# A change to a kernel

A Trainium2 kernel in raw Bass. Each change is traced through the code before it is run; then its result is given, and at the end why.

## The inputs

From the reference program:

~~~python
D_MODEL = 1024
BATCH = 1
SEQ = 2048
DEPTH = 1
D_MIX = D_MODEL
D_A = D_MIX // 4
D_B = D_MIX // 4
D_C = D_MIX // 2
A_HEADS = 4
A_HEAD_DIM = D_A // A_HEADS
SGU_CHUNK = 128
CONV_WIDTH = 31
C_HEADS = 4
C_HEAD_DIM = D_C // C_HEADS
HGRN_CHUNK = 64
LN_EPS = 1e-5
DEEPNORM_ALPHA = (2 * DEPTH) ** 0.25
DEEPNORM_BETA = (8 * DEPTH) ** -0.25
SPLIT_SIZES = (D_A, D_A, D_A, D_B, D_B, D_B, D_C, D_C, D_C, D_C)
D_IN = 3 * D_A + 3 * D_B + 4 * D_C
_first_inputs = first_inputs
_narrow_inputs = first_inputs
D_MIX_2 = D_MODEL
POOL_WINDOWS = (2, 4, 8, 16)
N_POOL_GROUPS = len(POOL_WINDOWS)
POOL_WIDTH = D_MIX_2 // 4
POOL_GROUP = POOL_WIDTH // N_POOL_GROUPS
DIFF_WIDTH = D_MIX_2 // 2
DIFF_HEAD_DIM = 64
DIFF_HEADS = DIFF_WIDTH // (2 * DIFF_HEAD_DIM)
SB_WIDTH = D_MIX_2 - POOL_WIDTH - DIFF_WIDTH
SB_HEAD_DIM = 64
SB_HEADS = SB_WIDTH // SB_HEAD_DIM
D_IN_2 = POOL_WIDTH + 3 * DIFF_WIDTH + 3 * SB_WIDTH
D_FF = -(-(8 * D_MODEL) // (3 * 256)) * 256
Q_BLOCK = 128
def setup_inputs(seed=0):
    out = dict(first_inputs(seed))
    for name, value in second_inputs(seed + 1).items():
        if name != "x":
            out[name + "_2"] = value
    return out
def setup_inputs(seed=0):
    import zlib
    import numpy as np
    out = dict(_drawn_inputs(seed))
    spreads = {}
    factors = {'lam_q2_2': 64.0, 'lam_k2_2': 64.0}
    for name, (base, spread) in spreads.items():
        noise = np.random.default_rng([zlib.crc32(name.encode()), seed]).standard_normal(out[name].shape)
        drawn = base * np.exp(spread * noise) if base else spread * noise
        out[name] = __import__('jax').numpy.asarray(drawn.astype(out[name].dtype))
    for name, factor in factors.items():
        out[name] = (out[name] * factor).astype(out[name].dtype)
    return out
~~~

## The kernel

This version passes the check below. Parts that the changes do not touch are left out, as marked.

~~~python
from contextlib import ExitStack
import concourse.bass as bass
from concourse import mybir
import numpy as np
ACT = mybir.ActivationFunctionType
ALU = mybir.AluOpType
AX = mybir.AxisListType
F32 = mybir.dt.float32
F32R = mybir.dt.float32r
BF16 = mybir.dt.bfloat16
I32 = mybir.dt.int32
S, D, T, F = 2048, 1024, 1024, 2816
# ... lines 13 to 31 left out
class Done:
    __slots__ = ("q", "fn", "waits", "used", "val", "dma")
    @property
    def sem(self):
        return self.dma[0] if self.dma else self.q.sem
    def value(self):
        return self.dma[1] if self.dma else self.val
def flat(waits):
    for w in waits:
        if w is None:
            continue
        if isinstance(w, (list, tuple)):
            yield from flat(w)
        else:
            yield w
class Queue:
    def __init__(self, sem):
        self.sem, self.ops = sem, []
    def __call__(self, fn, *waits):
        o = Done()
        o.q, o.fn, o.waits, o.used, o.val, o.dma = self, fn, list(flat(waits)), False, 0, None
        for w in o.waits:
# ... lines 54 to 56 left out
    def last(self):
        for o in reversed(self.ops):
            if not o.dma:
                return o
        return None
# ... lines 62 to 67 left out
    def emit(self, e):
        seen = {}
        for o in self.ops:
            need = {}
            for w in o.waits:
                k = id(w.sem)
                if k not in need or need[k][1] < w.value():
                    need[k] = (w.sem, w.value())
            for k, (sem, v) in need.items():
                if seen.get(k, 0) < v:
                    e.wait_ge(sem, v)
# ... lines 79 to 82 left out
            if o.dma:
                ins.then_inc(o.dma[0], 16)
            elif o.used:
                ins.then_inc(self.sem, 1)
class Slot:
    def __init__(self, ap=None, sem=None):
        self.ap, self.free, self.sem, self.n = ap, [], sem, 0
def take(slot):
    while slot.free is None:
        yield "blocked"
    w, slot.free = slot.free, None
    return w
def grab(slot):
    assert slot.free is not None
    w, slot.free = slot.free, None
    return w
def build(nc, xt, xr, w1, wo1, w2, wo2, wgu, wd, rep, par, sgu_t, lam, masks, rows, out):
    ctx = ExitStack()
    sem = lambda name: ctx.enter_context(nc.semaphore(name))
    sb = lambda name, shape, off, dt=F32: nc.alloc_sbuf_tensor_at(name, [128] + shape, dt, offset=off)
    PE, ACTQ, DVE, POOL, SP = (Queue(sem(n)) for n in ("s_pe", "s_act", "s_dve", "s_pool", "s_sp"))
    C0 = 1152
    off = C0
    R0 = C0 + 10752
# ... lines 107 to 131 left out
    SS = const("ss", [16])
    NB = const("nb", [12, 2, 2])
# ... lines 134 to 136 left out
    US = const("us", [2, 16])
# ... lines 138 to 140 left out
    RING = 3
    RH = sb("ring_hi", [RING, 1024], R0, F32R)
    RL = sb("ring_lo", [RING, 1024], R0 + 12288, F32R)
    RAW = sb("ring_raw", [3, 1024], R0 + 24576)
    A0 = R0 + 36864
    B0 = A0 + 65536
    W0 = B0 + 65536
    AH = sb("a_hi", [8, 1024], A0, F32R)
    AL = sb("a_lo", [8, 1024], A0 + 32768, F32R)
    BH = sb("b_hi", [8, 1024], B0, F32R)
    BL = sb("b_lo", [8, 1024], B0 + 32768, F32R)
# ... lines 152 to 158 left out
    SCT = sb("sct", [8, 128], B0)
    KT = sb("kt", [8, 128], B0 + 4096)
    TB = sb("tb", [1024], B0 + 32768)
    SBUF = sb("sstate", [8, 128], B0 + 32768 + 4096)
    HC = [sb(f"hc{i}", [1054], B0 + 20480 + 4224 * i) for i in range(2)]
    CT = sb("ct", [8, 256], B0 + 32768 + 20480)
    CS = sb("cs", [512], B0 + 32768 + 28672)
    CY = sb("cy", [512], B0 + 32768 + 30720)
    ACC = [sb(f"acc{i}", [1024], B0 + 8192 + 4096 * i) for i in range(2)]
    BG = [sb(f"bg{i}", [1024], B0 + 32768 + 8192 + 4096 * i) for i in range(2)]
    XR = sb("xres", [8, 1024], W0)
    HT1 = [sb(f"htmp{i}", [1024], o) for i, o in enumerate((W0 + 32768, A0, A0 + 32768))]
    REP = [sb(f"rep{i}", [1024], W0 + 36864 + 4096 * i) for i in range(3)]
    SH = [sb(f"sh{i}", [1024], A0 + 8192 + 8192 * i, F32R) for i in range(3)]
    SL = [sb(f"sl{i}", [1024], A0 + 12288 + 8192 * i, F32R) for i in range(3)]
    VST = sb("vst", [2, 8, 128], A0 + 40960)
    PX = [sb(f"px{i}", [1039], A0 + 49152 + 4160 * i) for i in range(3)]
    UB = (W0, B0)
    UK = [sb(f"uk{i}", [2, 2048], UB[i], F32R) for i in range(2)]
    UV = [sb(f"uv{i}", [16, 128], UB[i] + 16384) for i in range(2)]
    UQ = [sb(f"uq{i}", [2, 2, 512], (W0 + 24576, R0)[i], F32R) for i in range(2)]
    ROWB_B = [sb(f"rowb{i}", [2048], (B0 + 57344, W0 + 32768, W0 + 40960)[i]) for i in range(3)]
    ROWA_B = [sb(f"rowa{i}", [2048], B0 + 24576 + 8192 * i) for i in range(4)]
    ROWA_A = [sb(f"rowc{i}", [1024], B0 + 24576 + 4096 * i) for i in range(RA)]
    ROWB_A = [sb(f"rowd{i}", [1024], W0 + 32768 + 4096 * i) for i in range(4)]
    ORAW = [sb(f"oraw{i}", [8, 128], R0 + 8192 + 4096 * i) for i in range(2)]
    ATS = [sb(f"ats{i}", [512], R0 + 16384 + 2048 * i) for i in range(4)]
    wo_at = [[W0, W0 + 8192, B0 + 49152, W0 + 24576, W0 + 16384, B0 + 40960, B0 + 24576, B0 + 32768],
             [W0, W0 + 8192, W0 + 24576, W0 + 16384] + [B0 + 24576 + 8192 * i for i in range(4)]]
    WO = [[(sb(f"wo_h{hf}{k}", [1024], o, F32R), sb(f"wo_l{hf}{k}", [1024], o + 4096, F32R))
           for k, o in enumerate(at)] for hf, at in enumerate(wo_at)]
# ... lines 190 to 204 stand in the diff
    ONES = sb("ones", [128], W0 + 8192)
    RW = sb("rw", [512], W0 + 9216)
    LJ = sb("lj", [64], W0 + 12288)
    SM = sb("sm", [32], W0 + 13312)
    PSALL = ctx.enter_context(nc.psum_tensor("ps", [128, 4096], F32))
    PS = [PSALL[:, 512 * i:512 * i + 512] for i in range(8)]
    BK = [Slot(PS[i]) for i in range(8)]
    x1s = nc.dram_tensor("x1_scr", [16, 128, 1024], F32, kind="Internal").ap()
    ksc = nc.dram_tensor("k_scr", [6, 2, 128, 2048], F32, kind="Internal").ap()
    qsc = nc.dram_tensor("q_scr", [6, 2, 128, 1024], F32, kind="Internal").ap()
    vsc = nc.dram_tensor("v_scr", [6, 128, 16, 128], F32, kind="Internal").ap()
    dsems = {}
    def dma(q, key, dst, src, *waits):
        if key not in dsems:
            dsems[key] = [sem("d_" + key), 0, None]
        d = dsems[key]
        o = q(lambda e: e.dma_start(dst, src), d[2], *waits)
        d[1] += 16
        o.dma = (d[0], d[1])
        d[2] = o
        return o
    def engines():
        return [q.last() for q in (PE, ACTQ, DVE, POOL) if q.last()]
    def fence():
        return [q.last() for q in (PE, ACTQ, DVE, POOL) if q.last()] + [d[2] for d in dsems.values()]
    f32 = lambda ap: ap.bitcast(F32)
    act = lambda o, i, func, *w, **kw: ACTQ(lambda e: e.activation(o, i, func, **kw), *w)
    copy = lambda o, i, *w, **kw: act(o, i, ACT.Copy, *w, **kw)
    tt = lambda q, o, a, b, op, *w: q(lambda e: e.tensor_tensor(o, a, b, op=op), *w)
    ts = lambda q, o, a, s1, s2, op0, op1, *w: (
        q(lambda e: e.tensor_scalar(o, a, s1, s2, op0=op0, op1=op1), *w) if op1 is not None
# ... lines 236 to 238 left out
    mm = lambda o, l, r, start, stop, *w: PE(lambda e: e.matmul(o, l, r, start=start, stop=stop), *w)
    tr = lambda o, i, *w: PE(lambda e: e.transpose(o, i, IDF[0:i.shape[0], 0:i.shape[0]]), *w)
    def split(src, hi, lo, he, le, *waits):
        if he == "pool":
            a = ts(POOL, hi, src, 1.0, 0.0, ALU.mult, ALU.add, *waits)
        elif he == "act":
            a = copy(hi, src, *waits)
        else:
            a = ts(DVE, hi, src, 1.0, 0.0, ALU.mult, ALU.add, *waits)
        b = tt(POOL if le == "pool" else DVE, lo, src, f32(hi), ALU.subtract, a, *waits)
        return [a, b]
    def products(o, pairs, *waits, begin=True, end=True):
        n = len(pairs)
        for i, (ah, al, bh, bl, w) in enumerate(pairs):
            mm(o, ah, bh, begin and i == 0, False, w, *(waits if i == 0 else ()))
            mm(o, ah, bl, False, False)
            t = mm(o, al, bh, False, end and i == n - 1)
        return t
    def rsqrt(o, a, mul, eps, *waits):
        n = a.shape[1]
# ... lines 259 to 285 stand in the diff
            j["slot"], (hi, lo), waits = s, s.ap, grab(s)
            ptr["ring"] += 1
        else:
            g = j["gate"]() if j["gate"] else []
# ... lines 290 to 308 stand in the diff
            if not split_next():
                yield "blocked"
# ... lines 311 to 325 stand in the diff
            for p in range(parts):
# ... lines 327 to 334 stand in the diff
        nb = 0
        for name in ORDER2:
            for p in range(2 if name[1] == "v" else 1):
                job(f"w2{hf}{name}{p}", w2[nb])
                nb += 1
# ... lines 340 to 350 stand in the diff
    POOL(lambda e: e.memset(PH[:, :, :], 0.0))
    t_init = POOL(lambda e: e.memset(STATE[:, :, :], 0.0))
    gates["x0"] = []
    for _ in range(11):
        split_next()
    t_par = dma(ACTQ, "par", PT[:, :], par)
    t_sgu = dma(ACTQ, "sgu", WT[:, :, :], sgu_t.rearrange("p (h t) -> p h t", h=4))
    t_msk = dma(ACTQ, "msk", TMPC[:, :], masks)
    t_lam = dma(ACTQ, "lam", LAMT[:, :, :], lam.rearrange("p (h t) -> p h t", h=4))
    t_row = dma(ACTQ, "row", ROWT[0:1, :], rows)
    pre = {}
    def late():
        for _ in range(12):
            yield
        t_wt = POOL(lambda e: e.affine_select(WT[:, :, :], WT[:, :, :], [[0, 4], [1, 128]], ALU.is_ge, 0.0,
                                              base=0, channel_multiplier=-1), t_sgu)
# ... lines 367 to 371 left out
        t = tt(DVE, sg[0], pc("hg_lb"), pc("hg_lb"), ALU.subtract, t_par)
        t = act(sg[1], sg[0], ACT.Exp, t)
        t = DVE(lambda e: e.reciprocal(sg[2], sg[1]), t)
        t = tt(DVE, sg[3], sg[1], sg[2], ALU.mult, t)
        t = tt(DVE, LB[:, :], sg[3], sg[3], ALU.subtract, t)
        t_lb = ts(DVE, OML[:, :], LB[:, :], -1.0, 1.0, ALU.mult, ALU.add, t)
        a = stt(LJ[:, :], LAMT[:, 0, :], 1.0, LAMT[:, 1, :], ALU.mult, ALU.mult, t_lam, accum_out=SM[:, 24:25])
        b = stt(LJ[:, :], LAMT[:, 2, :], 1.0, LAMT[:, 3, :], ALU.mult, ALU.mult, a, accum_out=SM[:, 25:26])
        t = act(SM[:, 26:28], SM[:, 24:26], ACT.Exp, a, b)
        t = tt(DVE, SM[:, 28:29], SM[:, 26:27], SM[:, 27:28], ALU.subtract, t)
        t_nlam = ts(DVE, NLAM[:, :], SM[:, 28:29], 0.2, -1.0, ALU.add, ALU.mult, t)
        for _ in range(4):
# ... lines 384 to 394 left out
        BK[7].free, BK[6].free = [t], [t_b2]
        pre.update(idb=t_idb, mc=t_mc, ms=t_ms, dg=t_dg, lb=t_lb, nlam=t_nlam, b2=t_b2, wt=t_wt)
        pre["all"] = engines()
        yield
    def run(*threads):
        live = [[g, w] for g, w in threads]
        idle = 0
        while live:
# ... lines 403 to 414 left out
            assert idle < 40, "threads wait for each other"
    def first(hf, wbuf, wfree, ydone):
# ... lines 417 to 426 left out
        outs = [dsems[f"out{t}"][2] for t in (6, 7)] + [POOL.last()] if hf else []
        gts = Slot()
        gts.free = list(wfree) + outs
# ... lines 430 to 435 left out
        def feature(*names):
            for c in range(2):
                cs = slice(512 * c, 512 * c + 512)
                for name in names:
                    blk = yield from get(f"w1{hf}{name}0", 2 if name == names[-1] else 0)
                    wh, wl = blk["hl"]
# ... lines 442 to 458 left out
        def pair(name, dst, func, w0):
            b0 = yield from get(f"w1{hf}{name}0")
            b1 = yield from get(f"w1{hf}{name}1", 1)
            toks = []
            for tp in range(4):
                b, w = yield from bank()
                for s in range(2):
                    ti = 2 * tp + s
                    tc_ = slice(128 * ti, 128 * ti + 128)
# ... lines 468 to 487 left out
        def evac1(name, c, b, t):
            cs = slice(512 * c, 512 * c + 512)
# ... lines 490 to 541 left out
        def until(key, n=2):
            while len(ev.get(key, [])) < n:
                yield "blocked"
        def hgrn():
# ... lines 546 to 551 left out
            for h in range(4):
# ... lines 553 to 559 left out
                rdy = [t_k] + ev[f"q{h}"]
# ... lines 561 to 680 left out
                for g in range(2):
# ... lines 682 to 686 left out
                    cs = slice(512 * g, 512 * g + 512)
# ... lines 688 to 697 left out
                for g in range(2):
                    cs = slice(512 * g, 512 * g + 512)
# ... lines 700 to 716 left out
        def conv():
            hs, last, taps = [None, None], [None, None], [0, 0]
# ... lines 719 to 763 left out
            for i in range(2):
                for c in range(2):
# ... lines 766 to 770 left out
                    cs = slice(512 * c, 512 * c + 512)
# ... lines 772 to 777 left out
        def sgu():
# ... lines 779 to 791 left out
            for g in range(2):
                cs = slice(512 * g, 512 * g + 512)
# ... lines 794 to 936 left out
        at = dict(tile=0, a=0, b=0, turn=0)
# ... lines 938 to 972 left out
    def second(hf, hT, started, env):
# ... lines 974 to 976 left out
        vst, px, ns = Slot(), Slot(), [0]
# ... lines 978 to 989 left out
        def feature(names):
            at = {}
            for c in range(2):
                cs = slice(512 * c, 512 * c + 512)
                for name in names:
                    blk = yield from get(f"w2{hf}{name}0")
                    wh, wl = blk["hl"]
# ... lines 997 to 1018 left out
                    hi = copy(sh[:, cs], PS[b][:, :], t, ev[name, "w"])
                    lo = tt(DVE, sl[:, cs], PS[b][:, :], f32(sh[:, cs]), ALU.subtract, hi, ev[name, "w"])
# ... lines 1021 to 1033 left out
        def pair(name):
            b0 = yield from get(f"w2{hf}{name}0")
            b1 = yield from get(f"w2{hf}{name}1", 1)
            vw = yield from take(vst)
            es = []
            for tp in range(4):
                h = yield from hw((2 * tp, 2 * tp + 1))
                b, w = yield from bank()
                for s in range(2):
                    ti = 2 * tp + s
                    tc_ = slice(128 * ti, 128 * ti + 128)
# ... lines 1045 to 1076 left out
        def until(key, n=2):
            while len(ev.get(key, [])) < n:
                yield "blocked"
        def pool():
            for j in range(2):
# ... lines 1082 to 1085 left out
                rdy = [h] + ev[f"u{j}"]
                ph = ts(POOL, PH[:, j, :], e[:, 1024:1039], 1.0, 0.0, ALU.mult, ALU.add, rdy)
                t2 = tt(DVE, a[:, 0:1038], e[:, 0:1038], e[:, 1:1039], ALU.add, rdy, pw)
                if j == 0:
                    t4 = tt(DVE, b[64:128, 0:1036], a[64:128, 0:1036], a[64:128, 2:1038], ALU.add, t2, pw)
                    o0, o1, w0, w1_ = 14, 12, 2, 4
                    td = [t2, t4]
                else:
                    t4 = tt(DVE, b[:, 0:1036], a[:, 0:1036], a[:, 2:1038], ALU.add, t2, pw)
# ... lines 1095 to 1098 left out
                parts = []
# ... lines 1100 to 1113 left out
                for c in range(2):
# ... lines 1115 to 1118 left out
                    cs = slice(512 * c, 512 * c + 512)
# ... lines 1120 to 1128 left out
    def attention(hf, env):
# ... lines 1130 to 1133 left out
        loaded, qloaded = {}, {}
# ... lines 1135 to 1166 left out
        ROWA, ROWB = (ROWA_A, ROWB_A) if hf == 0 else (ROWA_B, ROWB_B)
        NA, NR = len(ROWA), len(ROWB)
# ... lines 1169 to 1180 left out
        def qk(st, r, b):
# ... lines 1182 to 1189 left out
            for c in range(0, wd_, 512):
                ww = min(512, wd_ - c)
                o = PSALL[:, 512 * j + c:512 * j + c + ww]
                ks = slice(1024 * b + c, 1024 * b + c + ww)
# ... lines 1194 to 1209 left out
        def score_units(st, fd):
            n, x = st["n"], st["x"]
            nblk = -(-n // 8)
            ra, rb = ROWA[x % NA], ROWB[x % NR]
# ... lines 1214 to 1225 left out
            def unit(r, b):
                t, src, sl, bk = qk(st, r, b)
                row, rf = ((ra, rowa[x % NA]), (rb, rowb[x % NR]))[r]
                e = DVE(lambda e_: e_.tensor_scalar(row[:, sl], src, -0.125, None, op0=ALU.mult, op1=ALU.min,
                                                    accum_out=NB[:, p, r, b:b + 1]), t, rf, fd, used.get(x - 12))
# ... lines 1231 to 1246 left out
        def combine(st, fd):
            x, L = st["x"], 128 * st["n"]
            ra, rb = ROWA[x % NA][:, 0:L], ROWB[x % NR][:, 0:L]
# ... lines 1250 to 1258 left out
        def stick(st):
            x, L = st["x"], 128 * st["n"]
            ra, rb = ROWA[x % NA], ROWB[x % NR]
# ... lines 1262 to 1292 left out
        def valued(fd):
            st, g, m, e, si = waiting.pop(0)
# ... lines 1295 to 1309 left out
            c1 = copy(ORAW[u % 2][:, i, vz], PS[b][:, vz], p, st["rl"], used.get(("oraw", u % 2, i // 4)), fd, scale=rl)
# ... lines 1311 to 1320 left out
        def value_units(st, fd):
            def unit(g):
                transposed(st, g, fd)
                while len(waiting) > 2:
                    valued(fd)
            return [lambda g=g: unit(g) for g in range(-(-st["n"] // 4))]
        def norm(st, g, fd):
# ... lines 1328 to 1334 left out
            c2 = act(ATS[si][:, :], ORAW[x][:, ts_, :].rearrange("p n v -> p (n v)"), ACT.Square,
                     used["ss", u, g], used.get(("ats", si)), fd)
            c3 = DVE(lambda e: e.tensor_reduce(US[:, x, ms], ATS[si][:, :].rearrange("p (n b) -> p n b", b=w),
# ... lines 1338 to 1344 left out
            def flip():
# ... lines 1346 to 1349 left out
                cs = slice(512 * g, 512 * g + 512)
                h_ = copy(AH[:, st["mt"], cs], PS[b][:, :], t, env["dense2d"], scale=g_)
# ... lines 1352 to 1357 left out
        def attend():
# ... lines 1359 to 1361 left out
            for s in ring:
                fd += yield from take(s)
            kbuf[1].free = list(env["dense2"])
            vbuf[1].free = list(env["dense2"])
            uqs[1].free = list(fd)
            N = len(steps)
            for x in range(N + LV):
                now[0] = x
                st = steps[x] if x < N else None
                mid = steps[x - 1] if 0 < x <= N else None
                old = steps[x - LV] if x >= LV else None
                if st:
                    while (st["u"], "k") not in loaded or (st["u"], st["i"] // 4) not in qloaded:
                        yield "blocked"
                A = score_units(st, fd) if st else []
                B = value_units(old, fd) if old else []
                order = [((k + 0.0) / len(A), 0, f) for k, f in enumerate(A)]
                order += [((k + 0.5) / len(B), 1, f) for k, f in enumerate(B)]
                if mid and mid["kind"] == "d":
                    order.append((-0.1, 2, lambda: exps(mid, 1, fd)))
                    order.append((0.3, 2, lambda: exps(mid, 0, fd)))
                    order.append((0.8, 2, lambda: combine(mid, fd)))
                elif mid:
                    order.append((-0.1, 2, lambda: stick(mid)))
                for _, _, f in sorted(order, key=lambda o: o[:2]):
                    f()
                    yield
                while tail and tail[0][0] <= x:
                    tail.pop(0)[1]()
                    yield
                while settle and settle[0][0] <= x:
                    _, k, v = settle.pop(0)
# ... lines 1394 to 1400 stand in the diff
                yield
                while settle:
                    _, k, v = settle.pop(0)
                    env["mix"][k] = v
                if len(tail) > 1:
                    tail.pop(0)[1]()
            env["attn"] = engines()
            for _ in range(8):
                yield
                while settle:
                    _, k, v = settle.pop(0)
                    env["mix"][k] = v
            for _, f in tail:
                f()
            for _, k, v in settle:
                env["mix"][k] = v
            for s in ring:
                s.free = engines()
# ... lines 1419 to 1487 stand in the diff
                bl.append(j)
            for t in range(8):
                tc_ = slice(128 * t, 128 * t + 128)
                for n in range(2):
# ... lines 1492 to 1502 stand in the diff
                    xacc[t][n] = [e]
                    BK[b].free = [e]
                if g == 10:
                    norm(t)
                    if t % 2:
                        last(t - 1)
                    if hf == 0 and t > 0 and ptr["split"] < where["w11glu10"]:
                        split_next()
                    if t and t % 2 == 0:
                        last(t - 1)
                if t % 2:
# ... lines 1514 to 1525 stand in the diff
            x = XR2[t][:, :]
            if t % 2:
                a = copy(x, x, fin[t], xacc[t], scale=RS[:, t:t + 1])
                a = tt(POOL, x, x, FG[:, :], ALU.mult, a, fin["fg"])
# ... lines 1530 to 1543 stand in the diff
        env = {"mix": {}}
        if hf == 0:
            wall = [j["done"] for j in jobs[:10]]
        else:
            wall = [q.last() for q in (PE, ACTQ, DVE)] + [dsems[f"out{t}"][2] for t in range(6)]
        ths = first(hf, wbuf, wall, ydone)
        class Ready:
            def __init__(self, d):
                self.d = d
            def __getitem__(self, k):
                return self.d[k]
        full = lambda d: all((k, c) in d for k in range(8) for c in range(2))
        def start1():
            if "sgu" not in ydone or "conv" not in ydone or not full(ydone):
                return None
            if "start1" not in env:
                env["start1"] = engines()
            return env["start1"]
        def start2():
            return env.get("attn")
# ... lines 1564 to 1567 left out
        def a1(p):
            env["a1"] = p
        def b1():
            env["o1"] = engines() + [spill[hf, t] for t in range(8)]
        after_hgrn = lambda: ydone["hgrn"] + wall if "hgrn" in ydone else None
        after_keys = lambda: env.get("qk")
        loads1 = [(t, after_hgrn) for t in range(4)] + [(-1, after_hgrn)] + [(t, start1) for t in (-2, -3, 4, 5, 6, 7)]
        loads2 = [(t, after_keys) for t in range(4)] + [(t, start2) for t in (-1, 4, 5, 6, 7)]
        p1 = project(hf, 1, BH, BL, ydone, begin1, start1, loads1, hT1, xd1, a1, b1)
        th2 = second(hf, hT1, lambda: "a1" in env, env)
        th3 = attention(hf, env)
        fth, a2, b2 = ffn(hf, hT2, xd2, env)
        p2 = project(hf, 2, AH, AL, env["mix"], begin2, start2, loads2, hT2, xd2, a2, b2)
        run(*([(late(), 1)] if hf == 0 else []), *ths, (p1, 1), *th2, *th3, (p2, 1), *fth)
        wbuf = env["w_end"]
    SP(None, [d[2] for d in dsems.values()])
# ... lines 1584 to 1602 left out
def layout(i):
# ... lines 1604 to 1612 left out
    gu = np.stack([f(i["w_gate_2"])[0], f(i["w_up_2"])[0]]).reshape(2, 8, 128, 22, 128)
# ... lines 1614 to 1668 left out
~~~

## The check

Each version is built for the chip and then run in the instruction-level simulator with its race detector on. The run must end, and the outputs must be finite and agree with the reference within bounds. A version can fail by a data race, a semaphore race, a deadlock, NaN or inf, wrong values, a read of memory that it has not written, or a refusal by the build. The simulator fills memory that was never written with NaN and refuses most reads of bytes that still belong to an earlier tile.

## Change 1, to the kernel above

~~~diff
--- before.py
+++ after.py
@@ -190,15 +190,20 @@
     XR2 = [sb(f"xres2{t}", [1024], B0 + 4096 * t + (32768 if t > 5 else 0)) for t in range(8)]
     HT2 = [sb(f"ht2{i}", [1024], W0 + 32768 + 4096 * i) for i in range(3)]
     REP2 = sb("rep2x", [1024], W0 + 45056)
-    AFH = sb("af_hi", [4, 1024], B0 + 24576, F32R)
-    AFL = sb("af_lo", [4, 1024], B0 + 40960, F32R)
-    WD = [(sb(f"wd_hi{i}", [1024], W0 + 8192 * i, F32R), sb(f"wd_lo{i}", [1024], W0 + 8192 * i + 4096, F32R))
-          for i in range(4)]
-    SIL = [sb(f"sil{i}", [512], W0 + 32768 + 2048 * i) for i in range(2)]
-    AT = [sb(f"at{i}", [512], W0 + 36864 + 2048 * i) for i in range(2)]
+    AFH = sb("af_hi", [2, 1024], B0 + 24576, F32R)
+    AFL = sb("af_lo", [2, 1024], B0 + 32768, F32R)
+    WD = [(sb(f"wd_hi{i}", [1024], B0 + 40960 + 8192 * i, F32R), sb(f"wd_lo{i}", [1024], B0 + 45056 + 8192 * i, F32R))
+          for i in range(2)]
+    TF = [(sb(f"tf_hi{i}", [4, 512], W0 + 16384 * i, F32R), sb(f"tf_lo{i}", [4, 512], W0 + 16384 * i + 8192, F32R))
+          for i in range(3)]
+    RHF, RLF = ([sb(f"{n}{i}", [1024], R0 + o + 4096 * i) for i in range(RING)] for n, o in (("rhf", 0), ("rlf", 12288)))
+    AHP, ALP = sb("a_hi_p", [8, 1024], A0), sb("a_lo_p", [8, 1024], A0 + 32768)
+    AFHP, AFLP = sb("af_hi_p", [2, 1024], B0 + 24576), sb("af_lo_p", [2, 1024], B0 + 32768)
+    TFP = [(sb(f"tf_hi_p{i}", [4, 512], W0 + 16384 * i), sb(f"tf_lo_p{i}", [4, 512], W0 + 16384 * i + 8192))
+           for i in range(3)]
     JUNK = sb("junk", [1024], W0 + 40960)
     FG = sb("fg", [1024], W0 + 45056)
-    XRAW = [sb(f"xraw{i}", [1024], B0 + 32768 + 4096 * i) for i in range(8)]
+    XRAW = [[sb(f"xraw{hf}{i}", [1024], (B0 + 32768, W0)[hf] + 4096 * i) for i in range(8)] for hf in range(2)]
     TMPC = sb("tmpc", [256], W0)
     LAMT = sb("lamt", [4, 64], W0 + 1024)
     ROWT = sb("rowt", [768], W0 + 2048)
@@ -259,27 +264,49 @@
         t = ts(POOL, o, a, mul, eps, ALU.mult, ALU.add, *waits)
         return tt(POOL, o, o, MHALF[:, 0:1].to_broadcast([128, n]), ALU.pow, t)
     jobs, where = [], {}
-    def job(name, src, dst=None, gate=None, eng=("pool", "pool"), raw=None):
+    def job(name, src, dst=None, gate=None, eng=("pool", "pool"), raw=None, wide=False, pair=0):
         where[name] = len(jobs)
-        jobs.append(dict(src=src, dst=dst, gate=gate, eng=eng, done=None, slot=None, raw=raw, own=raw is not None))
+        jobs.append(dict(src=src, dst=dst, gate=gate, eng=eng, done=None, slot=None, raw=raw, wide=wide, pair=pair,
+                         forms=[]))
     raw = [Slot(RAW[:, i, :]) for i in range(3)]
+    for i, r in enumerate(raw):
+        r.sem = f"raw{i}"
     ring = [Slot((RH[:, i, :], RL[:, i, :])) for i in range(RING)]
-    ptr = {"load": 0, "split": 0, "ring": 0, "raw": 0}
+    ptr = {"load": 0, "split": 0, "ring": 0}
+    wide = {"forms": None}
     def load_next():
         j = jobs[ptr["load"]]
         r, key = j["raw"], f"res{ptr['load'] % 8}"
+        if r is not None and r.free is None:
+            return False
         if r is None:
-            r, key = raw[ptr["raw"] % 3], f"raw{ptr['raw'] % 3}"
+            if wide["forms"] and not j["wide"] and wide["raw"] in raw:
+                raw.remove(wide["raw"])
+            r = raw[0]
             if r.free is None:
                 return False
-            ptr["raw"] += 1
+            key = r.sem
+            raw.append(raw.pop(0))
         j["raw"], j["loaded"] = r, dma(SP, key, r.ap, j["src"], grab(r))
         ptr["load"] += 1
         return True
+    half = []
     def split_next():
+        while half:
+            half.pop(0)()
+        while ptr["load"] < len(jobs) and load_next():
+            pass
+        if ptr["split"] == len(jobs):
+            return False
         n = ptr["split"]
         j = jobs[n]
+        if j["pair"]:
+            return combine_next(n, j)
+        if ptr["load"] <= n:
+            return False
         if j["dst"] is None:
+            if wide["forms"] and not narrow():
+                return False
             s = ring[ptr["ring"] % RING]
             if s.free is None:
                 return False
@@ -290,19 +317,93 @@
             if g is None:
                 return False
             (hi, lo), waits = j["dst"], g
-        while ptr["load"] <= n:
-            assert load_next()
-        he, le = j["eng"]
+        he, le = j["eng"][:2]
         src = j["raw"].ap
         if len(hi.shape) == 3:
             src = src.rearrange("p (a b) -> p a b", a=hi.shape[1])
+        j["hl"] = (hi, lo)
+        ptr["split"] += 1
+        if "later" in j["eng"]:
+            h_ = copy(hi, src, j["loaded"], waits)
+            def lower():
+                j["done"] = [h_, tt(POOL if le == "pool" else DVE, lo, src, f32(hi), ALU.subtract, h_, j["loaded"], waits)]
+                j["raw"].free = j["done"]
+            half.append(lower)
+            return True
         j["done"] = split(src, hi, lo, he, le, j["loaded"], waits)
-        j["hl"] = (hi, lo)
         j["raw"].free = j["done"]
-        ptr["split"] += 1
         while ptr["load"] < len(jobs) and load_next():
             pass
         return True
+    def widen():
+        if wide["forms"] is None:
+            z = [(ptr["ring"] + i) % RING for i in range(RING)]
+            parts = [[Slot((RH[:, i, h], RL[:, i, h])) for h in (slice(0, 512), slice(512, 1024))] for i in z[:2]]
+            parts.append([Slot(RHF[z[2]][:, 0:512]), Slot(RHF[z[2]][:, 512:1024]), Slot(RLF[z[2]][:, :])])
+            for s in parts[0] + parts[1] + parts[2]:
+                s.free = None
+            wide.update(forms=parts[0] + parts[1], n=0, left=list(zip(z, parts)))
+            wide["u"], wide["v"], wide["raw"] = parts[2]
+            wide["raw"].sem = "raw3"
+        while wide["left"] and ring[wide["left"][0][0]].free is not None:
+            i, part = wide["left"].pop(0)
+            w = grab(ring[i])
+            for s in part:
+                s.free = list(w)
+            if part[-1] is wide["raw"]:
+                raw.insert(0, wide["raw"])
+    def narrow():
+        every = wide["forms"] + [wide["u"], wide["v"], wide["raw"]]
+        if any(s.free is None for s in every):
+            return False
+        w = [list(flat(s.free)) for s in every]
+        z = [(ptr["ring"] + i) % RING for i in range(RING)]
+        ring[z[0]].free, ring[z[1]].free, ring[z[2]].free = w[0] + w[1], w[2] + w[3], w[4] + w[5] + w[6]
+        wide["forms"] = None
+        return True
+    def combine_next(n, j):
+        widen()
+        while ptr["load"] <= n:
+            if not load_next():
+                return False
+        if j["pair"] == 1:
+            ptr["split"] += 1
+            return True
+        k = len(j["forms"])
+        s = wide["forms"][wide["n"] % 4]
+        if s.free is None:
+            return False
+        waits = grab(s)
+        wide["n"] += 1
+        ra, rb = jobs[n - 1]["raw"].ap, j["raw"].ap
+        a1, a2, b1, b2 = ra[:, 0:512], ra[:, 512:1024], rb[:, 0:512], rb[:, 512:1024]
+        src = (a1, b2, a2, a1, b1, b2, a2)[k]
+        rdy = (jobs[n - 1], j, jobs[n - 1])[k]["loaded"] if k < 3 else j["sums"][k - 3]
+        j["forms"].append(dict(slot=s, hl=s.ap, done=split(src, *s.ap, "act", "pool", [rdy], waits)))
+        d = [f["done"] for f in j["forms"]]
+        if k == 1:
+            t1 = tt(POOL, b2, b1, b2, ALU.add, j["loaded"], d[1])
+            t3 = tt(POOL, b1, a1, b1, ALU.subtract, t1, jobs[n - 1]["loaded"])
+            t2 = tt(POOL, a1, b2, a1, ALU.subtract, t3, t1, d[0])
+            j["sums"] = [t2, t3, t1]
+        if k == 2:
+            j["sums"].append(tt(POOL, a2, a2, a1, ALU.subtract, j["sums"][0], d[2]))
+        if k == 6:
+            d = [f["done"] for f in j["forms"]]
+            jobs[n - 1]["raw"].free, j["raw"].free = [d[3], d[6]], [d[4], d[5]]
+            ptr["split"] += 1
+            while ptr["load"] < len(jobs) and load_next():
+                pass
+        return True
+    def getform(name, k, ahead=4):
+        n = where[name]
+        while len(jobs[n]["forms"]) <= k:
+            if not split_next():
+                yield "blocked"
+        for _ in range(ahead):
+            if not split_next():
+                break
+        return jobs[n]["forms"][k]
     def get(name, ahead=2):
         n = where[name]
         while ptr["split"] <= n:
@@ -311,15 +412,21 @@
         while ptr["split"] < min(len(jobs), n + ahead + 1):
             if not split_next():
                 break
+        if jobs[n]["done"] is None:
+            while half:
+                half.pop(0)()
         return jobs[n]
+    xraw = [[Slot(x[:, :]) for x in y] for y in XRAW]
+    for s in xraw[1]:
+        s.free = None
     gates = {}
     gate = lambda name: (lambda: gates.get(name))
     for hf in range(2):
         xj = lambda c, kp: job(f"x{hf}{c}{kp}", xt[hf, c, kp],
                                (AH[:, 2 * kp:2 * kp + 2, 512 * c:512 * c + 512],
                                 AL[:, 2 * kp:2 * kp + 2, 512 * c:512 * c + 512]),
-                               gate(f"x{hf}"), ("act", "dve"),
-                               Slot(XRAW[4 * c + kp][:, :]) if hf == 0 else None)
+                               gate(f"x{hf}"), ("act", "dve") + ("later",) * hf,
+                               xraw[hf][4 * c + kp])
         nb = 0
         for i, name in enumerate(ORDER1):
             parts = 2 if name in ("i0", "i1", "av0") else 1
@@ -327,8 +434,8 @@
                 job(f"w1{hf}{name}{p}", w1[nb])
                 nb += 1
             if i < 2:
-                for kp in range(4):
-                    xj(i, kp)
+                for kp in range(4 if hf == 0 else 8 * i):
+                    xj(*((i, kp) if hf == 0 else divmod(kp, 4)))
         for k, row in enumerate(ROWS1):
             job(f"wo1{hf}{k}", wo1[row], (AH[:, k, :], AL[:, k, :]) if k else None, gate(f"wo1{hf}"),
                 ("act", "dve") if k else ("pool", "pool"))
@@ -340,11 +447,13 @@
         for k, row in enumerate(ROWS2):
             job(f"wo2{hf}{k}", wo2[row], tuple(x[:, :] for x in WO[hf][k]), gate(f"wo2{hf}{k}"), ("act", "dve"))
         for g in range(11):
-            for m in range(4):
-                job(f"gu{hf}{g}{m}", wgu[4 * g + m])
+            for x in range(2):
+                for m in range(2):
+                    a, b = (x, m) if g == 0 else (m, x)
+                    job(f"gu{hf}{g}{x}{m}", wgu[4 * g + 2 * a + b], pair=m + 1 if g else 0, wide=True)
             for m in range(2):
-                s = 2 * (g % 2) + m
-                job(f"wd{hf}{g}{m}", wd[2 * g + m], (WD[s][0][:, :], WD[s][1][:, :]), gate(f"wd{hf}{g}"))
+                job(f"wd{hf}{g}{m}", wd[2 * g + m], (WD[m][0][:, :], WD[m][1][:, :]), gate(f"wd{hf}{g}"),
+                    ("act", ("pool", "dve")[m], "later"), wide=True)
     POOL(lambda e: e.memset(MHALF[:, :], -0.5))
     t_one = POOL(lambda e: e.memset(ONES[:, :], 1.0))
     POOL(lambda e: e.memset(CH[:, :, :], 0.0))
@@ -1394,7 +1503,7 @@
                     env["mix"][k] = v
                 if x == N - 1:
                     env["qk"] = grab(kbuf[1])
-                if x > N - 9 and ptr["split"] < where[f"gu{hf}00"]:
+                if x > N - 9 and ptr["split"] < where[f"gu{hf}000"]:
                     split_next()
             while waiting:
                 valued(fd)
@@ -1419,69 +1528,190 @@
         return [(qloader(), 1), (kloader(), 1), (vloader(), 1), (attend(), 1)]
     def ffn(hf, hT, xdone, env):
         ag = {}
-        sil = [Slot(SIL[i]) for i in range(2)]
-        atm = [Slot(AT[i]) for i in range(2)]
-        aslot = [Slot() for _ in range(2)]
-        for s in sil + atm + aslot:
-            s.free = None
-        nn = [0]
+        afree = Slot()
+        afree.free = None
         xacc = {}
         fin = {}
+        lo_, hi_ = slice(0, 512), slice(512, 1024)
+        XB = {"b11": (AH[:, 0:4, lo_], AL[:, 0:4, lo_]), "b21": (AH[:, 4:8, lo_], AL[:, 4:8, lo_]),
+              "b12": (AH[:, 0:4, hi_], AL[:, 0:4, hi_]), "b22": (AH[:, 4:8, hi_], AL[:, 4:8, hi_]),
+              "t1": (AH[:, 0:4, hi_], AL[:, 0:4, hi_]), "t2": TF[0], "t3": TF[1], "t4": TF[2]}
+        XP = {"t1": (AHP[:, 0:4, hi_], ALP[:, 0:4, hi_]), "t2": TFP[0], "t3": TFP[1], "t4": TFP[2]}
+        xt_ = {}
         def after_a(p):
             fin["go"] = True
-            gates[f"wd{hf}0"] = gates[f"wd{hf}1"] = [p]
+            gates[f"wd{hf}0"] = [p]
         def after_b():
             f = engines()
-            for s in sil + atm + aslot:
-                s.free = list(f)
+            afree.free = list(f)
             for t in range(8):
                 xacc[t] = [[xdone[t]], [xdone[t]]]
-            fin["fg"] = dma(SP, "fg", FG[:, :], rep[4], f)
             fin["f"] = f
-        def up(g):
-            while "go" not in fin:
+        def forms():
+            while "f" not in fin:
                 yield "blocked"
-            toks = {}
-            aw = None
-            for m in range(2):
-                for c in range(2):
-                    cs = slice(512 * c, 512 * c + 512)
-                    tp, bb = [], []
-                    for x in range(2):
-                        blk = yield from get(f"gu{hf}{g}{2 * m + x}", 2 - x)
-                        while any(q not in hT for q in range(4 * c, 4 * c + 4)):
-                            yield "blocked"
-                        b = 2 * (nn[0] % 2) + x
-                        w = yield from take(BK[b])
-                        wh, wl = blk["hl"]
-                        t = products(PS[b][:, :], [
-                            (wh[:, 128 * k:128 * k + 128], wl[:, 128 * k:128 * k + 128], AH[:, k, cs], AL[:, k, cs], None)
-                            for k in range(8)], w, blk["done"], [hT[q] for q in range(4 * c, 4 * c + 4)])
-                        if c == 1:
-                            blk["slot"].free = [t]
-                        tp.append(t)
-                        bb.append(b)
-                        yield
-                    s, a = sil[nn[0] % 2], atm[nn[0] % 2]
-                    nn[0] += 1
-                    w = yield from take(s)
-                    e = act(s.ap[:, :], PS[bb[0]][:, :], ACT.Silu, tp[0], w)
-                    BK[bb[0]].free = [e]
-                    w = yield from take(a)
-                    q = tt(DVE, a.ap[:, :], s.ap[:, :], PS[bb[1]][:, :], ALU.mult, e, tp[1], w)
-                    BK[bb[1]].free = [q]
-                    s.free = [q]
-                    if aw is None:
-                        aw = yield from take(aslot[g % 2])
-                    k = 2 * (g % 2) + m
-                    toks[m, c] = split(a.ap[:, :], AFH[:, k, cs], AFL[:, k, cs], "act", "dve", q, aw)
-                    a.free = toks[m, c]
+            for z in range(2):
+                ks = slice(2 * z, 2 * z + 2)
+                b11h, b11l, b12h, b12l, b21h, b21l, b22h, b22l = (
+                    f32(y[:, ks, :]) for n in ("b11", "b12", "b21", "b22") for y in XB[n])
+                t2l, t3l, t4h, t4l = XP["t2"][1][:, ks, :], XP["t3"][1][:, ks, :], *(y[:, ks, :] for y in XP["t4"])
+                r2h, r2l, r3h, r3l, r4h, r4l = (y[:, ks, :] for n in ("t2", "t3", "t4") for y in XB[n])
+                a = tt(DVE, t3l, b22h, b12h, ALU.subtract, fin["f"])
+                b = tt(POOL, t4h, b22l, b12l, ALU.subtract, fin["f"])
+                yield
+                t3 = tt(DVE, t3l, t3l, t4h, ALU.add, a, b)
+                c3 = copy(r3h, t3l, t3)
+                yield
+                a = tt(DVE, t2l, t3l, b11h, ALU.add, t3, fin["f"])
+                l3 = tt(POOL, r3l, t3l, f32(r3h), ALU.subtract, c3, a)
+                yield
+                t2 = tt(DVE, t2l, t2l, b11l, ALU.add, a)
+                c2 = copy(r2h, t2l, t2)
+                yield
+                a = tt(DVE, t4l, t2l, b21h, ALU.subtract, t2, fin["f"])
+                l2 = tt(POOL, r2l, t2l, f32(r2h), ALU.subtract, c2, a)
+                yield
+                t4 = tt(DVE, t4l, t4l, b21l, ALU.subtract, a)
+                c4 = copy(r4h, t4l, t4, t3)
+                yield
+                l4 = tt(POOL, r4l, t4l, f32(r4h), ALU.subtract, c4)
+                for n, d in (("t2", [c2, l2]), ("t3", [c3, l3]), ("t4", [c4, l4])):
+                    xt_.setdefault(n, []).extend(d)
+                yield
+            while "plain" not in fin:
+                yield "blocked"
+            for z in range(2):
+                ks = slice(2 * z, 2 * z + 2)
+                b22h, b22l, t2h, t2l = (f32(y[:, ks, :]) for n in ("b22", "t2") for y in XB[n])
+                t1h, t1l = (y[:, ks, :] for y in XP["t1"])
+                r1h, r1l = (y[:, ks, :] for y in XB["t1"])
+                a = tt(DVE, t1l, b22h, t2h, ALU.subtract, fin["plain"], xt_["t2"], xt_["t3"])
+                yield
+                b = tt(DVE, t1h, b22l, t2l, ALU.subtract, fin["plain"], xt_["t2"], xt_["t3"])
+                yield
+                t1 = tt(DVE, t1l, t1l, t1h, ALU.add, a, b)
+                c1 = copy(r1h, t1l, t1)
+                l1 = tt(POOL, r1l, t1l, f32(r1h), ALU.subtract, c1)
+                yield
+                xt_.setdefault("t1", []).extend([c1, l1])
+                yield
+        def plain():
+            toks, prods, pend = {}, {}, []
+            def finish(m, c, x, b, t):
+                z = slice(512 * c, 512 * c + 512)
+                a = AFLP[:, m, z]
+                if x == 0:
+                    e = act(a, PS[b][:, :], ACT.Silu, t, fin["f"])
+                    prods[m, c] = e
+                else:
+                    e = tt(DVE, a, a, PS[b][:, :], ALU.mult, prods[m, c], t)
+                    toks[m, c] = split(a, AFH[:, m, z], AFL[:, m, z], "act", "dve", e, fin["f"])
+                BK[b].free = [e]
+            for i, (m, c, x) in enumerate(((0, 0, 0), (0, 0, 1), (1, 0, 0), (0, 1, 0), (0, 1, 1), (1, 1, 0),
+                                           (1, 0, 1), (1, 1, 1))):
+                cs = slice(512 * c, 512 * c + 512)
+                blk = yield from get(f"gu{hf}0{m}{x}", 5 - 2 * m - x)
+                if i == 6:
+                    yield from getform(f"gu{hf}101", 1, 0)
+                while any(q not in hT for q in range(4 * c, 4 * c + 4)):
+                    yield "blocked"
+                w = yield from take(BK[i % 4])
+                wh, wl = blk["hl"]
+                t = products(PS[i % 4][:, :], [
+                    (wh[:, 128 * k:128 * k + 128], wl[:, 128 * k:128 * k + 128], AH[:, k, cs], AL[:, k, cs], None)
+                    for k in range(8)], w, blk["done"], [hT[q] for q in range(4 * c, 4 * c + 4)])
+                if c == 1:
+                    blk["slot"].free = [t]
+                pend.append((m, c, x, i % 4, t))
+                yield
+                while pend and "f" in fin:
+                    finish(*pend.pop(0))
+            ag[0] = toks
+            fin["plain"] = [t]
+        def winograd(g, x, between):
+            name = f"gu{hf}{g}{x}1"
+            n = [0]
+            def prod(b, tok, *waits):
+                f = yield from getform(name, n[0])
+                n[0] += 1
+                wh, wl = f["hl"]
+                h, l = XB[tok]
+                t = products(PS[b][:, :], [(wh[:, 128 * k:128 * k + 128], wl[:, 128 * k:128 * k + 128],
+                                            h[:, k, :], l[:, k, :], None) for k in range(4)],
+                             f["done"], fin["f"], xt_.get(tok), *waits)
+                f["slot"].free = [t]
+                return t
+            def at(m, c):
+                return (AFHP if x else AFLP)[:, m, 512 * c:512 * c + 512]
+            def finish(m, c, t):
+                z = slice(512 * c, 512 * c + 512)
+                a = AFLP[:, m, z]
+                if x == 0:
+                    toks[m, c] = [act(a, a, ACT.Silu, t)]
+                else:
+                    e = tt(DVE, a, a, at(m, c), ALU.mult, t, ag[g][m, c])
+                    h = copy(AFH[:, m, z], a, e)
+                    lows.append((m, c, z, a, h))
+            def lower():
+                while lows:
+                    m, c, z, a, h = lows.pop(0)
+                    toks[m, c] = [h, tt(DVE, AFL[:, m, z], a, f32(AFH[:, m, z]), ALU.subtract, h)]
+            toks, lows = {}, []
+            w = yield from take(BK[0])
+            while not all(len(xt_.get(k, [])) >= 4 for k in ("t2", "t3", "t4")):
+                yield "blocked"
+            p1 = yield from prod(0, "b11", w)
+            U, V = wide["u"], wide["v"]
+            while U.free is None:
+                widen()
+            u = copy(U.ap, PS[0][:, :], p1, grab(U))
+            BK[0].free = [u]
+            yield
+            if between is not None:
+                yield from between
+            aw = (yield from take(afree)) if x == 0 else []
+            w = yield from take(BK[1])
+            p4 = yield from prod(1, "t4", w)
+            yield
+            w = yield from take(BK[2])
+            p2 = yield from prod(2, "b21", w)
+            c11 = tt(DVE, at(0, 0), U.ap, PS[2][:, :], ALU.add, p2, u, aw)
+            BK[2].free = [c11]
+            finish(0, 0, c11)
+            yield
+            w = yield from take(BK[3])
+            p6 = yield from prod(3, "t2", w)
+            u = tt(DVE, U.ap, U.ap, PS[3][:, :], ALU.add, p6, u, c11)
+            BK[3].free = [u]
+            lower()
+            yield
+            w = yield from take(BK[2])
+            p7 = yield from prod(2, "t3", w)
+            v = tt(DVE, V.ap, U.ap, PS[2][:, :], ALU.add, p7, u, grab(V))
+            BK[2].free = [v]
+            c21 = tt(DVE, at(1, 0), V.ap, PS[1][:, :], ALU.subtract, v, p4, aw)
+            BK[1].free = [c21]
+            finish(1, 0, c21)
+            yield
+            w = yield from take(BK[0])
+            p5 = yield from prod(0, "t1", w)
+            c12 = tt(DVE, at(0, 1), U.ap, PS[0][:, :], ALU.add, p5, u, aw)
+            c22 = tt(DVE, at(1, 1), V.ap, PS[0][:, :], ALU.add, v, p5, aw)
+            U.free, V.free, BK[0].free = [v, c12], [c22, c21], [c22, c12]
+            lower()
+            finish(1, 1, c22)
+            yield
+            w = yield from take(BK[3])
+            p3 = yield from prod(3, "b22", w)
+            c12 = tt(DVE, at(0, 1), at(0, 1), PS[3][:, :], ALU.add, p3, c12)
+            BK[3].free = [c12]
+            lower()
+            finish(0, 1, c12)
+            lower()
             ag[g] = toks
-            if g == 10:
-                gates[f"x{hf + 1}"] = [t]
+            fin["wp"] = [p3]
+            yield
         def down(g):
-            while g not in ag:
-                yield "blocked"
             bl = []
             for m in range(2):
                 j = yield from get(f"wd{hf}{g}{m}", 0)
@@ -1492,11 +1722,8 @@
                     b = 4 + (2 * t + n) % 4
                     w = yield from take(BK[b])
                     ns = slice(512 * n, 512 * n + 512)
-                    pr = []
-                    for m in range(2):
-                        k = 2 * (g % 2) + m
-                        pr.append((AFH[:, k, tc_], AFL[:, k, tc_], WD[k][0][:, ns], WD[k][1][:, ns],
-                                   [ag[g][m, t // 4], bl[m]["done"]]))
+                    pr = [(AFH[:, m, tc_], AFL[:, m, tc_], WD[m][0][:, ns], WD[m][1][:, ns],
+                           [ag[g][m, t // 4], bl[m]["done"]]) for m in range(2)]
                     p = products(PS[b][:, :], pr, w)
                     xs = XR2[t][:, ns]
                     e = tt(DVE, xs, xs, PS[b][:, :], ALU.add, p, xacc[t][n])
@@ -1514,12 +1741,16 @@
                     yield
             if g == 10:
                 last(7)
-            aslot[g % 2].free = [p]
-            gates[f"wd{hf}{g + 2}"] = [p]
+                while hf == 0 and ptr["split"] < where["w11glu10"] and split_next():
+                    pass
+                while half:
+                    half.pop(0)()
+            afree.free = [p]
+            gates[f"wd{hf}{g + 1}"] = [p]
         def norm(t):
             if t == 0:
                 env["w_end"] = engines()
-            a = act(JUNK[:, :], XR2[t][:, :], ACT.Square, xacc[t], fin.get("j"), fin["f"], accum_out=SS[:, t:t + 1])
+            a = act(JUNK[:, :], XR2[t][:, :], ACT.Square, xacc[t], fin.get("j"), fin["wp"], accum_out=SS[:, t:t + 1])
             fin["j"] = a
             fin[t] = [a, rsqrt(RS[:, t:t + 1], SS[:, t:t + 1], 1.0 / D, 1e-6, a)]
         def last(t):
@@ -1530,14 +1761,24 @@
             else:
                 a = stt(x, x, RS[:, t:t + 1], FG[:, :], ALU.mult, ALU.mult, fin[t], fin["fg"], xacc[t])
             dma(SP, f"out{t}", out[hf * T + 128 * t:hf * T + 128 * t + 128, :], x, a)
-        def ups():
-            for g in range(11):
-                yield from up(g)
-        def downs():
-            for g in range(11):
-                yield from down(g)
-            env["w_end"] = env["w_end"] + [PE.last()]
-        return [(ups(), 1), (downs(), 1)], after_a, after_b
+        def main():
+            while "go" not in fin:
+                yield "blocked"
+            yield from plain()
+            for g in range(1, 11):
+                yield from winograd(g, 0, down(g - 1))
+                yield from winograd(g, 1, None)
+            gates[f"x{hf + 1}"] = fin["wp"]
+            if hf == 0:
+                for s in xraw[1]:
+                    s.free = fin["wp"]
+            fin["fg"] = dma(SP, "fg", FG[:, :], rep[4], fin["wp"])
+            for _ in range(2 if hf == 0 else 0):
+                split_next()
+            yield from down(10)
+            env["w_end"] = env["w_end"] + [PE.last()] + [jobs[where[f"x1{c}{kp}"]]["done"] for c in range(2)
+                                                         for kp in range(4) if hf == 0]
+        return [(main(), 1), (forms(), 2)], after_a, after_b
     wbuf = None
     for hf in range(2):
         ydone, hT1, hT2, xd1, xd2 = {}, {}, {}, {}, {}
~~~

### Trace

1. The hunks in order.
- Allocation: AFH/AFL shrink to 2x1024 at B0+24576 and B0+32768. WD becomes two pairs at B0+40960..57344. TF (three hi/lo pairs) takes W0..W0+49152. Plain-F32 views are added over AH, AL, AF, TF and the ring. A second XRAW set sits at W0..32768.
- Loader: `raw` becomes a rotating list; "later" lows, `widen`/`narrow` and `combine_next` (seven forms from two weight blocks) are added.
- Jobs: both x1 groups come after the second weight block; gu blocks are paired for g>0; two WD slots.
- `ffn`: g=0 is plain; g=1..10 run seven products instead of eight, banks 0..3, with `down` on 4..7. FG loads late.

2. Space: XR2 0..5 ends at B0+24576, AFH at 32768, AFL at 40960, WD at 57344, where XR2[6] starts. JUNK (W0+40960) and FG (W0+45056) overlap TF2's lo half; XRAW[1] overlaps TF0 and TF1. Those need ordering.

3. Algebra. With A11=a1, A12=a2, A21=b1, A22=b2, the k==1 code leaves b2=S1=A21+A22, b1=S3=A11-A21, a1=S2=S1-A11; after k==2, a2=S4=A12-S2. The order `(a1, b2, a2, a1, b1, b2, a2)` therefore gives A11, A22, A12, S2, S3, S1, S4. The products pair them with b11, t4, b21, t2, t3, t1, b22. `forms` makes T3=B22-B12, T2=T3+B11, T4=T2-B21, T1=B22-T2. Then C11=P1+P2, U2=P1+P6, U3=U2+P7, C21=U3-P4, C22=U3+P5, C12=U2+P5+P3. This is the Winograd variant, correct in every sign.

4. Names against data. For g>0 `a, b = (m, x)` loads wgu[4g+2m+x] as gu{g}{x}{m}; pair 1 is m=0 and pair 2 is m=1 of one x. For g=0 the name is {m}{x}, as `plain` reads it. Consistent.

5. In-place sums in raw. t1 waits d[1], the readers of old b2; t3 waits t1, the reader of old b1; t2 waits t3 and d[0]; t4 waits t2 and d[2]. The later forms wait `j["sums"][k - 3]`. Raw is freed by d[3], d[6] and d[4], d[5]. t2 also reads b2, but it precedes d[5]'s POOL subtraction and d[3] waits on it. No open overwrite.

6. Ring to forms, first trip. gu000, 001, 010 take slots r, r+1, r+2; gu011 takes r once i=3 frees gu000. Before i=6, i=4 and i=5 have freed r+1 and r+2, and ptr["ring"]%3 is r+1, so z=[r+1, r+2, r]. Four form halves open, enough for `getform(..., 1, 0)`. Slot r opens after i=7, so `while U.free is None: widen()` ends. Later trips find U.free set by `U.free, V.free, BK[0].free = ...`.

7. Does `narrow` strip a live buffer? It returns False while any form, U, V or the extra raw is None. During the last winograd's k=6 that form is still held. Loading the first w11 block (not wide) has already removed the extra raw from the list. The ring then inherits every reader's token, and in half 1 `widen` rebuilds from ptr["ring"].

8. Can forms and wd block each other? Forms of g need wd{g-1} split first; its gate comes from `down(g-2)`, run inside winograd(g-1, 0); wd0's gate comes from `after_a`. Form slots are freed after each product. Every wait names an operation already created, so only a build-time stall is possible.

9. Such a stall in `plain`: `finish` runs only under `while pend and "f" in fin`, while i=4 takes BK[0]. If "f" were still missing after i=3's yield, `take` would stay blocked with nothing left to free the bank. i=3 is c=1, so it first waits for hT[4..7], then yields once before the test. `after_b` is called in left-out project lines; its exact place relative to hT[7] cannot be read. The same place decides whether fin["f"] covers the AH writes that `forms` reads. The printed lines show no fault.

10. `forms` hazards. l3 (POOL, in place on t3l) waits c3 and DVE's `a`, the other reader. l2 waits c2 and the t4 start. c4 overwrites t4h after t3 read it. T1 overwrites b12 after fin["plain"] and after xt_["t2"], xt_["t3"], which follow the reads of b12 on DVE and POOL. winograd checks t2..t4 only: could p5 be issued before t1's tokens exist? T1 needs about eight yields at weight 2, and eight tiles of `down(0)` lie between. That gap is covered.

11. PSUM. P1 uses bank 0, P4 bank 1, P2 bank 2, P6 bank 3, P7 bank 2, P5 bank 0, P3 bank 3. Each reuse takes the reader's token: u, c11, then [u] of P6. Every DVE operation has at most one PSUM input, as the Trainium skill's PSUM page requires.

12. AF reuse. For x=0, writes to AFLP wait `aw`, the last matmul of down(g-1). For x=1 `aw` is [], yet the DVE passed that wait in x=0 and its writes also wait on newer products; the TensorE page says matmuls complete in program order. The AFH copy follows e, the reader of AFHP; lows are flushed before ag[g]=toks is used, because `lower()` is the last call. down(g-1) is issued before g overwrites anything.

13. WD at B0+40960 waits only `[p]` for g=0. Its bytes held WO blocks in both halves (B0+40960 and 49152; B0+24576+8192*i), and p already guarded other WO blocks under the old WD. Later ones wait down(g-1)'s p. "later" lows are flushed by `get` before `bl` uses done.

14. Tail of half 0. XRAW[1], FG and JUNK wait fin["wp"]=[p3], after every product that read TF; TF's other readers, T1 among them, are upstream through c1/l1 and p5. x1 writes AH after the same p3. The tail loop runs to w11glu10 and flushes `half`, and w_end gains the x1 done tokens. Whether w11glu10 lies past all eight x1 jobs depends on ORDER1, left out; the two prior split_next calls (the two blocks) suggest it does. A None would be skipped by `flat`.

15. Forecast: no fault found in the printed lines. The riskiest access is the x1 load into W0 over TF, closed by `s.free = fin["wp"]`; next is the "f" timing in `plain`, resting on left-out lines. A pass is expected.

Verdict before the run: it passes the check (chance of passing: 73 in 100).

### Result

The version passed the check.

## Why change 1 passed

A near version read memory that it had not written, or went out of bounds:

~~~text
RuntimeError: Attempt to read data for sbuf tensor a_lo_p_213 (id: 170) accessed memory that's potentially conflicting with
  - a_lo_77 (line 102, 
~~~

From that version to this one:

~~~diff
--- before.py
+++ after.py
@@ -1534,8 +1534,8 @@
         fin = {}
         lo_, hi_ = slice(0, 512), slice(512, 1024)
-        XB, XP = ({"b11": (h[:, 0:4, lo_], l[:, 0:4, lo_]), "b21": (h[:, 4:8, lo_], l[:, 4:8, lo_]),
-                   "b12": (h[:, 0:4, hi_], l[:, 0:4, hi_]), "b22": (h[:, 4:8, hi_], l[:, 4:8, hi_]),
-                   "t1": (h[:, 0:4, hi_], l[:, 0:4, hi_]), "t2": t[0], "t3": t[1], "t4": t[2]}
-                  for h, l, t in ((AH, AL, TF), (AHP, ALP, TFP)))
+        XB = {"b11": (AH[:, 0:4, lo_], AL[:, 0:4, lo_]), "b21": (AH[:, 4:8, lo_], AL[:, 4:8, lo_]),
+              "b12": (AH[:, 0:4, hi_], AL[:, 0:4, hi_]), "b22": (AH[:, 4:8, hi_], AL[:, 4:8, hi_]),
+              "t1": (AH[:, 0:4, hi_], AL[:, 0:4, hi_]), "t2": TF[0], "t3": TF[1], "t4": TF[2]}
+        XP = {"t1": (AHP[:, 0:4, hi_], ALP[:, 0:4, hi_]), "t2": TFP[0], "t3": TFP[1], "t4": TFP[2]}
         xt_ = {}
         def after_a(p):
@@ -1553,6 +1553,7 @@
             for z in range(2):
                 ks = slice(2 * z, 2 * z + 2)
-                b11h, b11l, b12h, b12l, b21h, b21l, b22h, b22l, t2h, t2l, t3h, t3l, t4h, t4l = (
-                    y[:, ks, :] for n in ("b11", "b12", "b21", "b22", "t2", "t3", "t4") for y in XP[n])
+                b11h, b11l, b12h, b12l, b21h, b21l, b22h, b22l = (
+                    f32(y[:, ks, :]) for n in ("b11", "b12", "b21", "b22") for y in XB[n])
+                t2l, t3l, t4h, t4l = XP["t2"][1][:, ks, :], XP["t3"][1][:, ks, :], *(y[:, ks, :] for y in XP["t4"])
                 r2h, r2l, r3h, r3l, r4h, r4l = (y[:, ks, :] for n in ("t2", "t3", "t4") for y in XB[n])
                 a = tt(DVE, t3l, b22h, b12h, ALU.subtract, fin["f"])
@@ -1563,5 +1564,5 @@
                 yield
                 a = tt(DVE, t2l, t3l, b11h, ALU.add, t3, fin["f"])
-                l3 = tt(POOL, r3l, t3l, t3h, ALU.subtract, c3, a)
+                l3 = tt(POOL, r3l, t3l, f32(r3h), ALU.subtract, c3, a)
                 yield
                 t2 = tt(DVE, t2l, t2l, b11l, ALU.add, a)
@@ -1569,10 +1570,10 @@
                 yield
                 a = tt(DVE, t4l, t2l, b21h, ALU.subtract, t2, fin["f"])
-                l2 = tt(POOL, r2l, t2l, t2h, ALU.subtract, c2, a)
+                l2 = tt(POOL, r2l, t2l, f32(r2h), ALU.subtract, c2, a)
                 yield
                 t4 = tt(DVE, t4l, t4l, b21l, ALU.subtract, a)
                 c4 = copy(r4h, t4l, t4, t3)
                 yield
-                l4 = tt(POOL, r4l, t4l, t4h, ALU.subtract, c4)
+                l4 = tt(POOL, r4l, t4l, f32(r4h), ALU.subtract, c4)
                 for n, d in (("t2", [c2, l2]), ("t3", [c3, l3]), ("t4", [c4, l4])):
                     xt_.setdefault(n, []).extend(d)
@@ -1582,5 +1583,6 @@
             for z in range(2):
                 ks = slice(2 * z, 2 * z + 2)
-                b22h, b22l, t2h, t2l, t1h, t1l = (y[:, ks, :] for n in ("b22", "t2", "t1") for y in XP[n])
+                b22h, b22l, t2h, t2l = (f32(y[:, ks, :]) for n in ("b22", "t2") for y in XB[n])
+                t1h, t1l = (y[:, ks, :] for y in XP["t1"])
                 r1h, r1l = (y[:, ks, :] for y in XB["t1"])
                 a = tt(DVE, t1l, b22h, t2h, ALU.subtract, fin["plain"], xt_["t2"], xt_["t3"])
@@ -1590,5 +1592,5 @@
                 t1 = tt(DVE, t1l, t1l, t1h, ALU.add, a, b)
                 c1 = copy(r1h, t1l, t1)
-                l1 = tt(POOL, r1l, t1l, t1h, ALU.subtract, c1)
+                l1 = tt(POOL, r1l, t1l, f32(r1h), ALU.subtract, c1)
                 yield
                 xt_.setdefault("t1", []).extend([c1, l1])
~~~

The checker ties bytes to the tensor name that wrote them: it refuses most reads of bytes that still belong to another tensor. That rule comes from the check's description and the message.

The change lays plain-F32 names over F32R names, such as `AHP`/`ALP` over `AH`/`AL`, `TFP` over `TF` and `AFLP` over `AFL`. The riskiest place is `forms`, which needs operands that earlier code wrote under `AH` and `AL`. The near version read them through `XP` (`for y in XP[n]`). Its message, a read of `a_lo_p` conflicting with `a_lo`, likely comes from `b = tt(POOL, t4h, b22l, b12l, ...)`; the message does not name the instruction.

The passing version reads them as `f32(y[:, ks, :])` from `XB`, a bitcast of the tensor that wrote them. The high parts that `copy` has just written as `r3h`, `r2h`, `r4h` and `r1h` are read as `f32(r3h)` and so on. The `XP` names remain only for scratch (`t2l`, `t3l`, `t4h`, `t4l`, `t1h`, `t1l`), each written under its plain name before it is read under it. `finish` and `lower` keep the same discipline: sums are written and read through `AFLP`/`AFHP`, and the rounded high part is read as `f32(AFH[...])`.

On a chip. No chip run of this version is shown, and a pass in the simulator leaves that open.

The trace in hindsight. The forecast was right. It rested on steps 3, 5, 10, 11 and 12 (algebra, in-place order, banks, AF reuse) and on step 14's `fin["wp"]`. The offsets 24576, 32768, 40960 and 57344, the slots z=[r+1, r+2, r] and the eight yields of T1 recount correctly.

The deciding rule was missed. Step 1 notes the plain views and step 10 orders their accesses in time, but no step asks under which name each byte was last written.

Step 9 rested on left-out project lines and step 14 partly on the unseen ORDER1. The run settles both for the simulator: the build did not stall, and the early reuse of `AH` and W0 drew no complaint.

To carry over. When a change lays a second tensor name over the same bytes, check for every read that the last write used that same name, or that the read is a bitcast of the tensor that wrote. Ordering in time does not settle this in a checker that tracks which tensor owns the bytes.
